# A change to a kernel

A Trainium2 kernel in Tile. Each change is traced through the code before it is run; then its result is given, and at the end why.

## The inputs

From the reference program:

~~~python
D_MODEL = 1024
BATCH = 1
SEQ = 1024
DEPTH = 1
DEC_BATCH = 8
DEC_SEQ = 1
PAST_LEN = 8192
PAGE_SIZE = 128
N_MEM = 256
RWKV_HEAD = 64
RWKV_HEADS = D_MODEL // RWKV_HEAD
RWKV_WIDTH = RWKV_HEADS * RWKV_HEAD
DECAY_LORA = 64
AAA_LORA = 64
GATE_LORA = 128
RWKV_PROJ = 3 * RWKV_WIDTH + DECAY_LORA + AAA_LORA + GATE_LORA
GN_EPS = 64e-5
LRU_WIDTH = D_MODEL
LRU_BLOCKS = 16
LRU_BLOCK = LRU_WIDTH // LRU_BLOCKS
CONV_WIDTH = 4
LRU_C = 8.0
N_BRANCH = 2
PROJ_WIDTH = RWKV_PROJ + 2 * LRU_WIDTH + N_BRANCH * D_MODEL
XA_HEADS = 4
XA_HEAD = D_MODEL // XA_HEADS
D_FF = 2816
DN_ALPHA = (2.0 * DEPTH) ** 0.25
DN_BETA = (8.0 * DEPTH) ** -0.25
LN_EPS = 1e-5
kernel_name = "hybrid_rwkv7_rglru_gated_decoder_step"
F32 = jnp.float32
~~~

The reference program's inputs, by name, type and shape:

~~~text
x_prompt: float32 [1, 1024, 1024]
x_sample: float32 [8, 1, 1024]
mem_prompt: float32 [1, 256, 1024]
cache_mem_k: float32 [1, 8, 256, 4, 256]
cache_mem_v: float32 [1, 8, 256, 4, 256]
state_rwkv: float32 [1, 8, 16, 64, 64]
state_rwkv_shift: float32 [1, 8, 3328]
state_lru: float32 [1, 8, 1024]
state_conv: float32 [1, 8, 3, 1024]
ln_g: float32 [1, 4, 1024]
ln_b: float32 [1, 4, 1024]
ffn1_wi: float32 [1, 1024, 5632]
ffn1_wo: float32 [1, 2816, 1024]
ffn2_wi: float32 [1, 1024, 5632]
ffn2_wo: float32 [1, 2816, 1024]
w_in: float32 [1, 1024, 7424]
shift_mu: float32 [1, 3328]
decay_w0: float32 [1, 1024]
decay_w2: float32 [1, 64, 1024]
aaa_a0: float32 [1, 1024]
aaa_a2: float32 [1, 64, 1024]
gate_g2: float32 [1, 128, 1024]
k_k: float32 [1, 1024]
k_a: float32 [1, 1024]
r_k: float32 [1, 16, 64]
gn_g: float32 [1, 1024]
gn_b: float32 [1, 1024]
conv_w: float32 [1, 4, 1024]
conv_b: float32 [1, 1024]
lru_wr: float32 [1, 16, 64, 64]
lru_br: float32 [1, 1024]
lru_wi: float32 [1, 16, 64, 64]
lru_bi: float32 [1, 1024]
lru_lambda: float32 [1, 1024]
w_mix_out: float32 [1, 1024, 1024]
xa_wq: float32 [1, 1024, 1024]
xa_wk: float32 [1, 1024, 1024]
xa_wv: float32 [1, 1024, 1024]
xa_wo: float32 [1, 1024, 1024]
~~~

## The kernel

This version passes the check below. Parts that the changes do not touch are left out, as marked.

~~~python
import itertools
import math
from contextlib import ExitStack
from types import SimpleNamespace
import concourse.bass as bass
import concourse.tile as tile
from concourse import mybir
from concourse._compat import with_exitstack
F32 = mybir.dt.float32
F32R = mybir.dt.float32r
AF = mybir.ActivationFunctionType
ALU = mybir.AluOpType
PSUM = bass.MemoryType.PSUM
D = 1024
NP = 1024
NS = 8
NT = NP + NS
DFF = 2816
KT = D // 128
# ... lines 20 to 24 left out
CH3 = [(0, 344), (344, 344), (688, 344)]
# ... lines 26 to 63 left out
def more_weights(S, ctx, raw=3, hl=3):
    for seq, nm, n, x in (("rawseq", "wraw", 1, raw), ("hlseq", "whl", 3, hl)):
        xp = ctx.enter_context(S.tc.tile_pool(name="x" + nm, bufs=x))
        S.hlx = xp
        setattr(S, seq, itertools.cycle([xp] * x + [getattr(S, nm)] * n))
def raw_tile(S):
    return next(S.rawseq).tile([128, 2 * HN], F32, tag="raw", name="raw")
def split_half(S, src, nm="w", hp=None, view=lambda t: t, to=None):
    nc = S.nc
    raw = raw_tile(S)[:, :512]
    S.wdma.dma_start(out=view(raw), in_=src)
    if to is None:
        hp = hp or next(S.hlseq)
        to = [hp.tile([128, 512], F32R, tag=nm + x, name=nm + x) for x in "hl"]
    hi, lo = to
    nc.scalar.activation(out=hi, in_=raw, func=AF.Identity)
    nc.vector.tensor_tensor(out=lo, in0=raw, in1=hi.bitcast(F32), op=ALU.subtract)
    return hi, lo
def load_split(S, src, nm="w", hp=None):
    return [split_half(S, src[:, 512 * i:512 * i + 512], nm, hp) for i in range(2)]
def ahead(S, src):
    S.rawseq = itertools.cycle([S.wraw])
    S.ahead = load_split(S, src, hp=S.whl)
# ... lines 87 to 91 left out
    wh, wl = w
    nc.tensor.matmul(ps, wh, xh, start=first, stop=False)
    nc.tensor.matmul(ps, wh, xl, start=False, stop=False)
    nc.tensor.matmul(ps, wl, xh, start=False, stop=last)
def gemm_tile(S, ps, w, xh, xl, c0, n, kt=KT):
# ... lines 97 to 110 left out
def ln_finish(S, st, li, c0, n, final=None, keep=None):
    S.pend.append((c0, c0 + n))
    return ln_stream(S, st, li, c0, n, final, keep)
def ln_stream(S, st, li, c0, n, final, keep):
# ... lines 115 to 129 left out
    for k in range(KT):
        d = acc[:, k, c0:c0 + n]
        nc.vector.tensor_tensor(out=d, in0=d, in1=mu[:, :n], op=ALU.subtract)
        sq.append(S.lnp.tile([128, 344], F32, tag="lnq", name="lnq", bufs=3))
# ... lines 134 to 175 left out
class UpForms:
    def __init__(self, S, ctx):
        self.S = S
        pool = ctx.enter_context(S.tc.tile_pool(name="ft", bufs=1))
        self.T = {i: [pool.tile([128, 4, 2 * HN], F32R, name="T%d%s" % (i, x)) for x in "hl"] for i in (2, 3, 4)}
        self.tmp = ctx.enter_context(S.tc.tile_pool(name="ftt", bufs=2))
    def build(self):
        S = self.S
        nc, acc = S.nc, S.acc
        sub = lambda o, a, b, by=nc.vector: by.tensor_tensor(out=o, in0=a, in1=b, op=ALU.subtract)
        for p in range(2):
            yield from settled(S, 2 * HN * p, 2 * HN)
            N1, N2 = (slice(2 * HN * p + HN * i, 2 * HN * p + HN * i + HN) for i in range(2))
            N = slice(HN * p, HN * p + HN)
            to = lambda i, k: [t[:, k, N] for t in self.T[i]]
# ... lines 191 to 204 left out
        S = self.S
# ... lines 206 to 213 left out
        c0 = 2 * HN * p + HN * c
        return [t[:, r + k, c0:c0 + HN] for t in (self.S.HH, self.S.HL)]
def ffn(S, octx, wi, wo, li, src, pre=(), final=None, keep=None, after=None):
    nc, tc = S.nc, S.tc
    HID = S.dram.tile([JT, 128, NT], F32, name="HID%d" % li)
    with ExitStack() as ctx:
# ... lines 220 to 226 left out
        X = UpForms(S, uctx)
        tmp = pool(uctx, "ftmp", 2)
# ... lines 229 to 255 left out
        def left(j):
# ... lines 257 to 264 left out
            def parts(x):
                hp = next(S.hlseq)
                to = [hp.tile([128, 512], F32R, tag="w" + y, name="w" + y) for y in "hl"]
# ... lines 268 to 323 left out
        hd, wt = {}, {}
        S.hlseq = itertools.cycle([S.whl] * 2 + [S.hlx] * 2)
        def loads(js, to=None):
            for j in js:
                hd[j] = to() if to else (S.HH[:, j % KT, :], S.HL[:, j % KT, :])
                for p in range(2):
                    N = slice(2 * HN * p, 2 * HN * p + 2 * HN)
# ... lines 331 to 336 left out
        S.norms = Norms(S, octx)
        hlast = pool(ctx, "fhl", 3)
        xw = pool(ctx, "fwo", 5)
        S.hlseq = itertools.cycle([S.hlx] * 2 + [xw] * 2 + [S.whl] * 3 + [xw] * 3 + [S.hlx] * 2)
# ... lines 341 to 353 left out
        def down_last(js, ni, st):
            for m in range(KT):
                down_tile(js, m, ni, st)
                yield
        banks = itertools.cycle([ps])
        last = lambda: [hlast.tile([128, NT], F32R, tag="h" + x, name="h" + x) for x in "hl"]
        for g, js in enumerate(groups[:-1]):
            loads(groups[g + 1], last if g + 2 == len(groups) else None)
            for m in range(KT):
                for ni in range(3):
                    down_tile(js, m, ni)
            if 2 <= g < 6:
                for k in (2 * g - 4, 2 * g - 3):
                    for p in range(2):
                        a = S.acc[:, k, 2 * HN * p:2 * HN * p + 2 * HN]
                        x = raw_tile(S)
                        nc.sync.dma_start(out=x, in_=src[k, :, 2 * HN * p:2 * HN * p + 2 * HN])
# ... lines 371 to 374 left out
        for ni in range(3):
            st = SimpleNamespace()
            weave((down_last(groups[-1], ni, st), KT), *pre)
            pre = [(ln_finish(S, st, li, *CH3[ni], final, keep), LN_STEPS)]
    return pre
def setup(ctx, tc, I):
    nc = tc.nc
    S = SimpleNamespace(tc=tc, nc=nc, pend=[])
    S.const = ctx.enter_context(tc.tile_pool(name="const", bufs=1))
    S.hp = ctx.enter_context(tc.tile_pool(name="hp", bufs=1))
    S.wraw = ctx.enter_context(tc.tile_pool(name="wraw", bufs=1))
    S.whl = ctx.enter_context(tc.tile_pool(name="whl", bufs=3))
    S.wdma = nc.sync
    S.dram = ctx.enter_context(tc.tile_pool(name="dram", bufs=1, space=bass.MemoryType.DRAM))
    S.ones_d = S.const.tile([128, 128], F32, name="ones_d")
    nc.vector.memset(S.ones_d, 1.0 / D)
    S.lng = S.const.tile([128, 4, KT], F32, name="lng")
    S.lnb = S.const.tile([128, 4, KT], F32, name="lnb")
    nc.sync.dma_start(out=S.lng, in_=I["ln_g"])
    nc.sync.dma_start(out=S.lnb, in_=I["ln_b"])
    S.mhalf = S.const.tile([128, 8], F32, name="mhalf")
    nc.vector.memset(S.mhalf, -0.5)
    S.ident = S.const.tile([128, 128], F32, name="ident")
    nc.sync.dma_start(out=S.ident, in_=I["cst"][:, 0:128])
    S.HH = S.hp.tile([128, KT, NT], F32R, name="HH")
    S.HL = S.hp.tile([128, KT, NT], F32R, name="HL")
    return S
def load_x(S, xT, c0, n):
    nc = S.nc
    S.pend.append((c0, c0 + n))
    def stream():
        for k in range(KT):
# ... lines 407 to 409 left out
            nc.vector.tensor_tensor(out=S.HL[:, k, c0:c0 + n], in0=a, in1=S.HH[:, k, c0:c0 + n].bitcast(F32),
                                    op=ALU.subtract)
# ... lines 412 to 414 left out
class Norms:
    def __init__(self, S, ctx):
        self.ctx = ctx.enter_context(ExitStack())
        pool = lambda name, **k: self.ctx.enter_context(S.tc.tile_pool(name=name, side="right", **k))
        S.acc = pool("acc", bufs=1).tile([128, KT, NT], F32, name="acc")
        S.lnp = pool("lnp", bufs=1)
        ps = pool("lnps", bufs=2, space=PSUM)
        S.lnps = lambda: ps.tile([128, 512], F32, tag="ln", name="ln")
    def close(self):
# ... lines 424 to 432 stand in the diff
    STT = lambda o, a, s, b, op0, op1: nc.vector.scalar_tensor_tensor(out=o, in0=a, scalar=s, in1=b, op0=op0,
                                                                    op1=op1)
    TSC = lambda o, a, s1, s2, op0, op1: nc.vector.tensor_scalar(out=o, in0=a, scalar1=s1, scalar2=s2, op0=op0,
                                                               **({"op1": op1} if op1 is not None else {}))
    ACT = lambda o, a, f=AF.Identity, **kw: nc.scalar.activation(out=o, in_=a, func=f, **kw)
    half = (slice(0, 64), slice(64, 128))
    with ExitStack() as ctx:
        cp = ctx.enter_context(tc.tile_pool(name="mc", bufs=1))
        dr = ctx.enter_context(tc.tile_pool(name="mdr", bufs=2, space=DRAM))
# ... lines 442 to 444 left out
        psg = lambda n: pst("g", n, 2)
        psi = lambda n: pst("m", n, 1)
        psm = lambda n: pst("m", n, 1)
        pss = lambda n: pst("sc", n, 2)
# ... lines 449 to 454 left out
        for i, t in enumerate((mask, ones1, ones64)):
# ... lines 456 to 459 left out
        V = {nm: vec[:, i, :] for i, nm in enumerate(
            ("w0", "a0", "kk", "ka", "rk", "gng", "gnb", "cb", "br", "bi", "lam", "cw0", "cw1", "cw2", "cw3"))}
# ... lines 462 to 466 left out
        TSC(oka, V["ka"], -0.5, 1.0, ALU.mult, ALU.add)
        hv = {}
        for nm in ("w0", "a0", "ka", "br", "bi"):
            hv[nm] = cp.tile([128, 8], F32, name="h" + nm)
            TSC(hv[nm], V[nm], 0.5, None, ALU.mult, None)
# ... lines 472 to 474 left out
        ACT(sa, V["lam"], AF.Abs)
# ... lines 476 to 478 left out
        TTo(sa, sa, sb, ALU.mult)
        TTo(sb, sa, sa, ALU.mult)
        nc.vector.memset(sd, 1.0 / 17)
        for q in (15, 13, 11, 9, 7, 5, 3, 1):
            TTo(sd, sd, sb, ALU.mult)
            TSC(sd, sd, 1.0 / q, None, ALU.add, None)
        STT(sa, sa, 2.0, sd, ALU.mult, ALU.mult)
        TSC(sb, V["lam"], -1.0, 0.0, ALU.mult, ALU.max)
        TTo(sa, sa, sb, ALU.add)
        TSC(sp8, sa, 4.0, None, ALU.mult, None)
        TSC(nsp8, sa, -4.0, None, ALU.mult, None)
        shs = cp.tile([128, 26, 8], F32, name="shs")
        nc.sync.dma_start(out=shs, in_=I["shift"])
        lst = cp.tile([128, 8, 8], F32, name="lst")
        nc.sync.dma_start(out=lst, in_=I["lru"])
        cst = cp.tile([128, 8, 3, 8], F32, name="cst")
        nc.sync.dma_start(out=cst, in_=I["conv"])
        TTs = [cp.tile([128, 8, 64], F32, name="TT%d" % i) for i in range(2)]
# ... lines 497 to 513 stand in the diff
        def tiles(p):
            return ((p, GR, AF.Identity, 1.0), (8 + p, GK, AF.Identity, 1.0), (16 + p, GV, AF.Identity, 1.0),
                    (26 + p, GL, AF.Identity, 1.0), (34 + p, GE, AF.Gelu_apprx_tanh, 1.0), (50 + p, G1, AF.Tanh, 0.5),
                    (42 + p, G0, AF.Tanh, 0.5))
        def ends(p, early):
            for i in range(3 if early else 0):
                nc.sync.dma_start(out=O["shift"][:, 8 * i + p, :], in_=GD[p][:, i, NP - 1:NT])
            if not early:
# ... lines 522 to 539 stand in the diff
            ep_ = c2.enter_context(tc.tile_pool(name="lorae", bufs=2))
            lps = c2.enter_context(tc.tile_pool(name="lorap", bufs=6, space=PSUM))
            psl = lambda n: lps.tile([128, 512], F32, tag="g", name="g")[:, :n]
            R = [lp.tile([128, 1 + NT], F32, name="LR%d" % i) for i in range(2)]
            X = [lp.tile([128, NT], F32, name="LX%d" % i) for i in range(2)]
            L = [[lp.tile([128, NT], F32R, name="L%s%d" % (x, i)) for x in "HL"] for i in range(2)]
            def low_in(i, w, cs):
                for c0, n in cs:
                    q = psl(n)
                    yield from cols(w, c0, n, q)
                    ACT(R[i][:, 1 + c0:1 + c0 + n], q)
                    ACT(X[i][:, c0:c0 + n], q, scale=omu[:, 24 + i:25 + i])
            def first():
                w = [S.ahead] + [load_split(S, I["w_in"][mt]) for mt in (25, *(x[0] for x in tiles(0)[:2]))]
                for cs in ([c] for c in CH3):
                    for i in range(2):
                        yield from low_in(i, w[i], cs)
                    for i in range(2):
                        yield from project(0, *tiles(0)[i], w[2 + i], cs, psl, lp)
            def low_out():
                for i in range(2):
                    r, x, (xh, xl) = R[i], X[i], L[i]
                    m1 = mu[:, 24 + i:25 + i]
                    nc.vector.memset(r[:, 0:1], 0.0)
                    STT(x[:, 0:NP], r[:, 0:NP], m1, x[:, 0:NP], ALU.mult, ALU.add)
                    STT(x[:, NP:NT], shs[:, 24 + i, :], m1, x[:, NP:NT], ALU.mult, ALU.add)
                    nc.sync.dma_start(out=O["shift"][:, 24 + i, :], in_=r[:, NP:NT + 1])
# ... lines 567 to 571 left out
                    TTo(xl, x, xh.bitcast(F32), ALU.subtract)
                    yield
                    yield
                for p in range(S.npairs):
# ... lines 576 to 580 left out
                    TTo(ll, lw, lh.bitcast(F32), ALU.subtract)
                    for c0, n in CH3:
                        t = ep_.tile([128, 3, 344], F32, tag="t", name="t")[:, :, :n]
                        for i, (P_, x) in enumerate(((half[0], 0), (half[1], 0), (slice(0, 128), 1))):
# ... lines 585 to 593 left out
                        nc.sync.dma_start(out=GD[p][:, GZ:GA + 1, c0:c0 + n], in_=t[:, 0:2])
                        nc.sync.dma_start(out=GD[p][:, GG, c0:c0 + n], in_=t[:, 2])
                        yield
            def rest():
                for p, i in ((0, 2), (1, 0), (1, 1), (1, 2)):
                    x = tiles(p)[i]
                    yield from project(p, *x, load_split(S, I["w_in"][x[0]]), CH3, psl, lp)
                    if i == 2:
                        ends(p, True)
                ready.update((p, i) for p in range(2) for i in range(3))
# ... lines 604 to 616 stand in the diff
        def inv_norm(sq, ob, c, op, q, r, tag, wait=2):
            q = q.rearrange("p (t h) -> p t h", h=2)
            for t in range(2):
                nc.tensor.matmul(q[:, t, :], sq[:, 128 * t:128 * t + 128], ob, start=True, stop=True)
            v = tmp(tag, 4, 2)
            TSC(v, q.rearrange("p t h -> p (t h)"), c, None, op, None)
            nc.gpsimd.tensor_tensor(out=v, in0=v, in1=mhalf[:, 0:4], op=ALU.pow)
            ACT(sq.rearrange("p (g c) -> p g c", c=64), v.unsqueeze(2).to_broadcast([128, 4, 64]))
            for _ in range(wait):
# ... lines 626 to 631 left out
        def stage(U, i):
            p, n, P, st = U.p0 + i, U.n, Ps[U.p0 + i], U.st
            col = lambda t: t[:, p:p + 1]
            c0, w = NCW[n]
            assert all((p, j) in ready for j in range(3))
            R = ta.tile([128, 3, 265], F32, tag="R", name="R", bufs=1)
            if n == 0:
                nc.vector.memset(R[:, :, 0:1], 0.0)
                nc.sync.dma_start(out=R[:, :, 1:1 + w], in_=GD[p][:, 0:3, 0:w])
            else:
                nc.sync.dma_start(out=R[:, :, 0:1 + w], in_=GD[p][:, 0:3, c0 - 1:c0 + w])
            za = ta.tile([128, 2, 264], F32, tag="za", name="za", bufs=1)
            nc.sync.dma_start(out=za[:, :, :w], in_=GD[p][:, GZ:GA + 1, c0:c0 + w])
            xs = []
            for j in range(3):
                x = tmp("x%d" % j)[:, :w]
                mt = 8 * j + p
                ACT(x, R[:, j, 1:1 + w], scale=omu[:, mt:mt + 1])
                STT(x[:, 0:256], R[:, j, 0:256], mu[:, mt:mt + 1], x[:, 0:256], ALU.mult, ALU.add)
                if n == 3:
                    STT(x[:, 256:264], shs[:, mt, :], mu[:, mt:mt + 1], x[:, 256:264], ALU.mult, ALU.add)
                xs.append(x)
                yield
            xr, xk, xv = xs
            sg, a = za[:, 0, :w], za[:, 1, :w]
            ku, s2 = tmp("ku")[:, :w], tmp("s2")[:, :w]
            ACT(ku, xk, scale=col(V["kk"]))
            ACT(s2, ku, AF.Square)
            yield
            rs = yield from inv_norm(s2[:, 0:256], ob1, 1e-24, ALU.max, psm(4), lambda: psm(256), "ivs")
            ept = tmp("ep")
            va = ept[:, :w]
            if n == 3:
                P.sv = t1.tile([128, 6, 8], F32, tag="sv", name="sv", bufs=4)
                P.sg = t1.tile([128, 3, 8], F32, tag="sg", name="sg", bufs=4)
                nc.vector.tensor_copy(out=P.sv[:, 3, :], in_=ku[:, 256:264])
                nc.vector.tensor_copy(out=P.sv[:, 4, :], in_=a[:, 256:264])
            TTo(ku[:, 0:256], ku[:, 0:256], rs, ALU.mult)
            ACT(va, a, scale=col(hv["ka"]), bias=col(oka))
            TTo(xk, xk, va, ALU.mult)
            STT(a[:, 0:256], a[:, 0:256], 1.0, ku[:, 0:256], ALU.add, ALU.mult)
            yield
            STT(s2, xk, col(V["rk"]), xr, ALU.mult, ALU.mult)
# ... lines 675 to 685 stand in the diff
            nc.vector.tensor_tensor_scan(out=cs, data0=rst, data1=sg[:, 0:256], initial=0.0, op0=ALU.mult,
                                         op1=ALU.add)
            cs3 = c3(cs)
            nc.vector.tensor_copy(out=ref[:, 4 * n:4 * n + 4], in_=cs3[:, :, 31])
            TTo(cs3, cs3, ref[:, 4 * n:4 * n + 4].unsqueeze(2).to_broadcast([128, 4, 64]), ALU.subtract)
            nc.vector.tensor_copy(out=dend[:, 4 * n:4 * n + 4], in_=cs3[:, :, 63])
            if n == 3:
                for j, t in ((0, xr), (2, xk), (5, xv)):
                    nc.vector.tensor_copy(out=P.sv[:, j, :], in_=t[:, 256:264])
                ACT(P.sv[:, 1, :], sg[:, 256:264], AF.Exp, scale=-C0)
            yield
            sgm = sg[:, 0:256]
            TTo(sgm, cs, sgm, ALU.subtract)
            ACT(ep, cs, AF.Exp, scale=-C0)
            ACT(cs, cs, AF.Exp, scale=C0)
# ... lines 701 to 703 left out
            BN = ta.tile([128, 4, 3, 64], F32, tag="BN", name="BN")
            STT(AR[:, :, 0, :], c3(ku), -1.0, c3(sgm), ALU.mult, ALU.mult)
            TTo(AR[:, :, 1, :], c3(xr), c3(ep), ALU.mult)
            STT(BN[:, :, 0, :], c3(a), 0.5, c3(cs), ALU.mult, ALU.mult)
            TTo(BN[:, :, 1, :], c3(xk), c3(cs), ALU.mult)
            yield
            nc.gpsimd.tensor_copy(out=BN[64:128, :, 2, :], in_=BN[64:128, :, 0, :])
            SC, BK, QZ = [], [], U.QZ[:, i]
            bn = lambda h, c: BN[half[h], c, h:h + 2, :].rearrange("p x s -> p (x s)")
            q = [pss(512).rearrange("p (c t) -> p c t", t=128) for _ in range(2)]
            for c in range(4):
                for h in range(2):
                    nc.tensor.matmul(q[h][:, c, :], bn(h, c), AR[half[h], c, :, :].rearrange("p x s -> p (x s)"),
                                     start=True, stop=True)
            for h in range(2):
                sc = st.tile([128, 4, 128], F32, tag="SC%d" % h, name="SC%d" % h)
                TTo(sc, q[h], mask.unsqueeze(1).to_broadcast([128, 4, 128]), ALU.mult)
                for b in range(2):
                    r0 = 64 * h + 32 * b
                    nc.sync.dma_start(out=U.D1[b, h, 4 * i:4 * i + 4].rearrange("c s t -> s c t"),
                                      in_=sc[r0:r0 + 32, :, 32 * b:32 * b + 32])
                ACT(U.L21[64 * h:64 * h + 32, 4 * i:4 * i + 4, :], sc[64 * h:64 * h + 32, :, 32:64])
                SC.append(sc)
                yield
            q = [pss(256).rearrange("p (c t) -> p c t", t=64) for _ in range(2)]
            for c in range(4):
                for h in range(2):
                    nc.tensor.transpose(q[h][:, c, :], bn(h, c), ident[half[h], half[h]])
            for h in range(2):
                bk = st.tile([128, 4, 64], F32, tag="BK%d" % h, name="BK%d" % h)
                ACT(bk, q[h])
                BK.append(bk)
# ... lines 736 to 739 left out
            for c2 in range(2):
                for h in range(2):
                    ACT(QZ[half[1 - h], c2::2, h, :], q[half[c2], :, 64 * h:64 * h + 64])
            if n == 0:
                for h in range(2):
                    nc.vector.memset(QZ[half[h], 0, h, :], 0.0)
            U.AR.append(AR)
            U.SC.append(SC)
            U.BK.append(BK)
        def inverse(U):
            TT = U.TT
            iv = ta.tile([128, 32, 32], F32, tag="iv", name="iv")
# ... lines 752 to 754 left out
            tq = ta.tile([128, 8, 32], F32, tag="tq", name="tq")
            pr = ta.tile([128, 256], F32, tag="pr", name="pr")
            nc.sync.dma_start(out=tq, in_=I["cst"][:, 768:1024].rearrange("p (a b) -> p a b", b=32))
            for i in range(1, 32):
# ... lines 759 to 761 left out
                nc.vector.tensor_reduce(out=tq[:, 0:m, i], in_=pv, axis=mybir.AxisListType.X, op=ALU.add)
# ... lines 763 to 768 left out
            TB = ta.tile([128, 4, 32], F32, tag="TB", name="TB")
            for h in range(2):
                for b in range(2):
                    r0 = 64 * h + 32 * b
                    nc.sync.dma_start(out=TT[r0:r0 + 32, :, 32 * b:32 * b + 32], in_=D2[b, h].rearrange("c s i -> s c i"))
                    nc.sync.dma_start(out=TB[r0:r0 + 32], in_=D2[1, h, b::2].rearrange("c s i -> s c i"))
            for _ in range(17):
                yield
            TN = ta.tile([128, 8, 32], F32, tag="TN", name="TN")
            M1 = ta.tile([128, 256], F32, tag="pr", name="M1").rearrange("p (c s) -> p c s", s=64)
            q = psi(256).rearrange("p (c s) -> p c s", s=64)
            for h in range(2):
                B0 = slice(64 * h, 64 * h + 32)
                nc.vector.transpose(out=TN[B0], in_=TT[B0, :, 0:32])
                for c in range(0, 8, 2):
                    nc.tensor.matmul(q[half[h], c // 2, :], U.L21[B0, c:c + 2, :].rearrange("p c t -> p (c t)"),
                                     TN[B0, c:c + 2, :].rearrange("p c s -> p (c s)"), start=True, stop=True)
            yield
            TTo(M1, q, S.bd32.unsqueeze(1).to_broadcast([128, 4, 64]), ALU.mult)
            q = psi(128).rearrange("p (c s) -> p c s", s=32)
            for h in range(2):
                for c in range(4):
                    nc.tensor.matmul(q[half[h], c, :], M1[half[h], c, :], TB[half[h], c, :], start=True, stop=True)
            for h in range(2):
                for b in range(2):
                    r0 = 64 * h + 32 * b
                    ACT(TT[64 * h:64 * h + 32, b::2, 32:64], q[r0:r0 + 32])
            yield
            for i in range(2):
                for h in range(2):
                    ACT(U.SC[i][h][half[h], :, 0:64], U.AR[i][half[h], :, 0, :])
        def branch(p, n, P):
            col = lambda t: t[:, p:p + 1]
            c0, w = NCW[n]
            while (p, G1) not in ready:
                yield
            if n == 0:
                P.wg = ta.tile([128, 2, 128], F32, tag="wg", name="wg", bufs=2)
                nc.sync.dma_start(out=P.wg, in_=I["lruw"][p])
            wg = P.wg
            cb = tmp("cb", 267)
            if n == 0:
                nc.vector.memset(cb[:, 0:3], 0.0)
                nc.sync.dma_start(out=cb[:, 3:3 + w], in_=GD[p][:, GL, 0:w])
            else:
                nc.sync.dma_start(out=cb[:, 0:3 + w], in_=GD[p][:, GL, c0 - 3:c0 + w])
            ge = ta.tile([128, 2, 264], F32, tag="ge", name="ge")[:, :, :w]
            nc.sync.dma_start(out=ge, in_=GD[p][:, GE:G1 + 1, c0:c0 + w])
            xc = tmp("xc")[:, :w]
            ACT(xc, cb[:, 3:3 + w], scale=col(V["cw3"]), bias=col(V["cb"]))
            for j in range(3):
                STT(xc[:, 0:256], cb[:, j:j + 256], col(V["cw%d" % j]), xc[:, 0:256], ALU.mult, ALU.add)
                if n == 3:
                    STT(xc[:, 256:264], cst[:, p, j, :], col(V["cw%d" % j]), xc[:, 256:264], ALU.mult, ALU.add)
            yield
            gr, gi, th = tmp("gr")[:, :w], tmp("gi")[:, :w], tmp("cb", 267)[:, :w]
            for i, (g, b) in enumerate(((gr, "br"), (gi, "bi"))):
                q = psm(w)
                nc.tensor.matmul(q, wg[:, i, :], xc, start=True, stop=True)
                ACT(g, q, AF.Tanh, scale=0.5, bias=col(hv[b]))
                yield
            ACT(th, gr, AF.Tanh, scale=col(sp8), bias=col(sp8))
            ACT(gr, gr, AF.Exp, scale=col(nsp8), bias=col(nsp8))
            yield
            STT(gi, gi, 1.0, xc, ALU.add, ALU.mult)
            ACT(xc, gr, AF.Square)
            STT(th, xc, 1.0, th, ALU.add, ALU.mult)
# ... lines 836 to 844 stand in the diff
            P.hl = tmp("hl", 9, 4)
            if n == 3:
                TTo(hs[:, 256:264], gr[:, 256:264], lst[:, p, :], ALU.mult)
                TTo(hs[:, 256:264], hs[:, 256:264], gi[:, 256:264], ALU.add)
                nc.vector.tensor_copy(out=P.hl, in_=hs[:, 255:264])
                nc.sync.dma_start(out=O["lru"][:, p, :], in_=P.hl)
            else:
                nc.vector.tensor_copy(out=P.hl[:, 0:1], in_=hs[:, 255:256])
                P.hl = P.hl[:, 0:1]
# ... lines 854 to 860 stand in the diff
            ACT(S.HH[:, k, c0:c0 + n], e)
            TTo(S.HL[:, k, c0:c0 + n], e, S.HH[:, k, c0:c0 + n].bitcast(F32), ALU.subtract)
# ... lines 863 to 872 stand in the diff
            nc.tensor.matmul(Y, ones64, ysb, start=True, stop=True)
            TTo(ysb, ysb, Y, ALU.subtract)
            ACT(sq, ysb, AF.Square)
            yield
# ... lines 877 to 890 stand in the diff
            else:
                assert "h" in ready
                direct(p, 256 * n, 256, ysb)
        def chain(U, V):
            n = U.n
            TT = U.TT
            scl = tmp("scl", 8, 2).rearrange("p (i c) -> p i c", c=4)
            TTo(scl, U.dend[:, :, 4 * n:4 * n + 4], U.ref[:, :, 4 * n + 1:4 * n + 5], ALU.add)
            ACT(scl, scl, AF.Exp, scale=-C0)
            Y = pst("y", 512, 2)
            Yc = Y.rearrange("p (i c t) -> p i c t", c=4, t=64)
            both = list(itertools.product(range(2), range(2)))
            for c in range(4):
                QZ, SC, BK, AR = U.QZ, U.SC, U.BK, U.AR
                ch = psc(384).rearrange("p (x i t) -> p x i t", i=2, t=64)
                pw, pu, pz = (ch[:, x] for x in range(3))
                for i, h in both:
                    nc.tensor.matmul(pw[half[h], i], SC[i][h][:, c, 0:64], QZ[:, i, c, h, :], start=i == 0, stop=i == 1)
                wsb = tmp("wsb", 128, 2).rearrange("p (i t) -> p i t", t=64)
                nc.vector.tensor_copy(out=wsb, in_=pw)
                yield
                for i, h in both:
                    nc.tensor.matmul(pu[half[h], i], TT[half[h], 4 * i + c, :], wsb[half[h], i], start=i == 0, stop=i == 1)
                for i, h in both:
                    nc.tensor.matmul(Yc[half[h], i, c, :], QZ[half[h], i, c, h, :], AR[i][half[h], c, 1, :], start=i == 0,
                                     stop=False)
                for i, h in both:
                    nc.tensor.matmul(pz[half[h], i], ident[half[h], half[h]], QZ[half[h], i, c, h, :], start=i == 0,
                                     stop=False)
                nc.vector.tensor_copy(out=QZ[half[0], :, c, 0, :], in_=pu[half[0]])
                ACT(QZ[half[1], :, c, 1, :], pu[half[1]])
                yield
                for i, h in both:
                    nc.tensor.matmul(pz[half[h], i], BK[i][h][:, c, :], QZ[:, i, c, h, :], start=False, stop=i == 1)
                for i, h in both:
                    nc.tensor.matmul(Yc[half[h], i, c, :], QZ[:, i, c, h, :], SC[i][h][:, c, 64:128], start=False,
                                     stop=i == 1)
                if n == 3 and c == 3:
                    sf = tmp("sf", 128).rearrange("p (i t) -> p i t", t=64)
                    dst = [sf[half[h]] for h in range(2)]
                elif c == 3:
                    dst = [V.QZ[half[h], :, 0, h, :] for h in range(2)]
                else:
                    dst = [QZ[half[h], :, c + 1, h, :] for h in range(2)]
                for h in range(2):
                    TTo(dst[h], pz[half[h]], scl[half[h], :, c:c + 1].to_broadcast([64, 2, 64]), ALU.mult)
                if c < 3:
                    yield
            if n == 3:
                for i in range(2):
                    nc.sync.dma_start(out=O["prwkv"][U.p0 + i], in_=sf[:, i])
            yield itertools.chain(*(post(U.p0 + i, n, Y[:, 256 * i:256 * i + 256]) for i in range(2))), 14
        def samples_a(p, P):
            sv, sg = P.sv, P.sg
            nc.sync.dma_start(out=sg[:, 1, :], in_=GD[p][:, GG, NP:NT])
            v = tmp("v8", 8, 4, t1)
            ACT(v, sv[:, 3, :], AF.Square)
# ... lines 948 to 953 left out
            TTo(sv[:, 3, :], sv[:, 3, :], v, ALU.mult)
            STT(sv[:, 4, :], sv[:, 4, :], 1.0, sv[:, 3, :], ALU.add, ALU.mult)
            q = psm(128)[0:40]
            nc.tensor.transpose(q, sv[:, 0:5, :].rearrange("p j b -> p (j b)"), ident)
            s = tmp("gsq", 256)[0:40, 0:128]
            ACT(s, q)
            P.T3 = dr.tile([40, 128], F32, tag="T3", name="T3")
            nc.sync.dma_start(out=P.T3, in_=s)
        def samples_b(p, P):
            y, T3 = tmp("y8", 8, 4, t1), P.T3
            P.y8 = y
            sv = P.sv
# ... lines 966 to 1000 stand in the diff
            e0 = tmp("e0", 8, 4, t1)
            nc.sync.dma_start(out=e0, in_=GD[p][:, G0, NP:NT])
            while len(P.lm) < 4:
                yield
            v = tmp("w8", 8, 4, t1)
            q = psm(8)
            nc.tensor.matmul(q, ones64, y, start=True, stop=True)
            TTo(y, y, q, ALU.subtract)
            ACT(v, y, AF.Square)
# ... lines 1010 to 1013 left out
            nc.gpsimd.tensor_tensor(out=v, in0=v, in1=mhalf, op=ALU.pow)
            STT(sg[:, 1, :], e0, 1.0, sg[:, 1, :], ALU.add, ALU.mult)
            yield
            yield
            STT(y, y, col(V["gng"]), v, ALU.mult, ALU.mult)
            STT(y, y, col(V["gnb"]), sg[:, 0, :], ALU.add, ALU.add)
            STT(y, y, 0.5, sg[:, 1, :], ALU.mult, ALU.mult)
            STT(y, sg[:, 2, :], 0.5, y, ALU.mult, ALU.add)
            if p < S.npairs - 2:
                nc.sync.dma_start(out=MG[p, :, NP:NT], in_=y)
# ... lines 1024 to 1033 stand in the diff
                                      256 * j < c0 + n):
                            yield
                        e = tmp("ev", 344, 2)[:, :n]
                        nc.sync.dma_start(out=e, in_=MG[k, :, c0:c0 + n])
# ... lines 1038 to 1044 stand in the diff
        def out_last(n, w, st_, tags=(("g", 2),)):
            c0, n = NCW[n]
            tags = itertools.cycle(tags)
            nc.sync.dma_start(out=S.acc[:, :, c0:c0 + n], in_=HD[:, :, c0:c0 + n].rearrange("m p c -> p m c"))
            for m in range(KT):
                tag, bufs = next(tags)
                q = pst(tag, n, bufs)
                for i in range(2):
                    k = KT - 2 + i
                    mm3(nc, q, wblock(w[i], m), S.HH[:, k, c0:c0 + n], S.HL[:, k, c0:c0 + n], i == 0, i == 1)
# ... lines 1055 to 1058 left out
                STT(a, q, 1.0 / ALPHA, a, ALU.mult, ALU.add)
                ln_stat_step(S, st_, m, c0, n)
                yield
        S.bd32 = cp.tile([128, 64], F32, name="bd32")
        nc.sync.dma_start(out=S.bd32, in_=I["cst"][:, 1024:1088])
        Ps = []
        units = []
        def stage_unit(t):
            g, n = divmod(t, 4)
            U = SimpleNamespace(p0=2 * g, n=n, TT=TTs[t % 2], AR=[], SC=[], BK=[])
            if n == 0:
# ... lines 1070 to 1076 stand in the diff
            U.QZ = U.st.tile([128, 2, 4, 2, 64], F32, tag="QZ", name="QZ", bufs=bufs)
            U.L21 = ta.tile([128, 8, 32], F32, tag="L21", name="L21", bufs=2)
            U.D1 = dr.tile([2, 2, 8, 32, 32], F32, tag="D1", name="D1")
            units.append(U)
            for i in range(2):
                yield from stage(U, i)
            for i in range(2 if n == 3 else 0):
                yield from samples_a(U.p0 + i, Ps[U.p0 + i])
        def branches(ts):
            for t in ts:
                for i in range(2):
                    p = 2 * (t // 4) + i
                    yield from branch(p, t % 4, Ps[p])
        def part(g, n):
            yield from itertools.islice(g, n)
        def pairs_of(f, g):
# ... lines 1093 to 1099 stand in the diff
        for t in range(nu):
            g, n = divmod(t, 4)
            s = [(chain(units[t - 1], units[t]), 13)] if t else []
            s.append((inverse(units[t]), 52))
            if t + 1 < nu:
                s.append((stage_unit(t + 1), 40 if n == 2 else 34))
            to = nu if t == nu - 1 else t
# ... lines 1107 to 1121 stand in the diff
                         view=lambda t: t.rearrange("p (m c) -> p m c", c=128)) for i in range(2)]
             for k in (KT - 2, KT - 1)]
        sts = [SimpleNamespace() for _ in NCW]
        norm = lambda n: (ln_finish(S, sts[n], 1, *NCW[n]), LN_STEPS)
        def early():
            for n in range(2):
                yield from out_last(n, w, sts[n])
                yield norm(n)
        kps = ctx.enter_context(tc.tile_pool(name="kps", bufs=1, space=PSUM))
        mem = memory_kv(S, ctx, I, O, lambda n: kps.tile([128, 512], F32, tag="kv", name="kv")[:, :n])
        weave((chain(units[-1], None), 45), (early(), 43), (part(mem, 35), 20))
# ... lines 1133 to 1138 left out
def memory_kv(S, ctx, I, O, psg):
    nc, tc = S.nc, S.tc
    S.KD = S.dram.tile([8, 128, 256], F32, name="KD")
    S.VD = S.dram.tile([2, 128, 1024], F32, name="VD")
    pool = ctx.enter_context(tc.tile_pool(name="kp", bufs=2))
    mp = ctx.enter_context(tc.tile_pool(name="kmp", bufs=1))
    mh, ml = (mp.tile([128, KT, 256], F32R, name=nm) for nm in ("memh", "meml"))
    for k in range(KT):
        t = pool.tile([128, 256], F32, tag="mi", name="mi")
        nc.sync.dma_start(out=t, in_=I["memT"][128 * k:128 * k + 128, :])
        nc.scalar.activation(out=mh[:, k], in_=t, func=AF.Identity)
        nc.vector.tensor_tensor(out=ml[:, k], in0=t, in1=mh[:, k].bitcast(F32), op=ALU.subtract)
        if k % 2:
            yield
    for m in range(8):
        w = load_split(S, I["wk"][m])
        q = psg(256)
        for k in range(KT):
            mm3(nc, q, wblock(w, k), mh[:, k], ml[:, k], k == 0, k == KT - 1)
            if k == 3:
                yield
        t = pool.tile([128, 256], F32, tag="mi", name="mo")
# ... lines 1161 to 1164 left out
    for c in range(4):
        q = psg(512).rearrange("p (t c) -> p t c", c=256)
        for kp in range(4):
            wh, wl = split_half(S, I["wv"][4 * c + kp])
            for k, t in itertools.product(range(2), range(2)):
                T, C = slice(128 * t, 128 * t + 128), slice(256 * k, 256 * k + 256)
                k = 2 * kp + k
                mm3(nc, q[:, t], (mh[:, k, T], ml[:, k, T]), wh[:, C], wl[:, C], k == 0 and t == 0, k == KT - 1 and t == 1)
            yield
        for i in range(2):
            t = pool.tile([128, 256], F32, tag="mi", name="vo")
            nc.scalar.activation(out=t, in_=q[:, i], func=AF.Identity)
            for to in (S.VD, O["mv"]):
                nc.sync.dma_start(out=to[i, :, 256 * c:256 * c + 256], in_=t)
        yield
def attention(S, I, li, pre, after, keep):
    nc, tc = S.nc, S.tc
    SCL = 1.0 / 16.0
    with ExitStack() as ctx:
        ps = ctx.enter_context(tc.tile_pool(name="aps", bufs=1, space=PSUM))
        more_weights(S, ctx, 1, 5)
        op = ctx.enter_context(tc.tile_pool(name="ao", bufs=5))
        qp = ctx.enter_context(tc.tile_pool(name="aq", bufs=4))
        dr = ctx.enter_context(tc.tile_pool(name="adr", bufs=2, space=bass.MemoryType.DRAM))
        kv = ctx.enter_context(tc.tile_pool(name="akv", bufs=2))
        t1 = ctx.enter_context(tc.tile_pool(name="at", bufs=1))
# ... lines 1191 to 1193 left out
        def split(h, l, src):
            nc.scalar.activation(out=h, in_=src, func=AF.Identity)
# ... lines 1196 to 1199 left out
        def softmax(s, np_, tag):
# ... lines 1201 to 1204 left out
            sm = t1.tile([128, 1], F32, tag="sm" + tag, name="sm", bufs=4)[0:np_]
# ... lines 1206 to 1233 left out
        def attend(h):
            (kh, vh), (kl, vl) = ((t[:, 0], t[:, 1]) for t in KV[h])
            for n in range(4):
                qh, ql = Q[h][n]
                ph, pl = (t1.tile([128, 2, 256], F32R, tag=x, name=x) for x in ("ph", "pl"))
                ps_ = []
                for t in range(2):
                    T = slice(128 * t, 128 * t + 128)
# ... lines 1242 to 1247 left out
                for t in range(2):
                    T = slice(128 * t, 128 * t + 128)
# ... lines 1250 to 1297 left out
        def down(hs, n, w, st=None, tags=(("g", 2),)):
# ... lines 1299 to 1352 left out
    S = setup(ctx, tc, I)
# ... lines 1354 to 1356 left out
    S.npairs = 8
    nc.sync.dma_start(out=O["conv2"], in_=I["conv"][:, :, 1:3, :])
    S.norms = Norms(S, ctx)
# ... lines 1360 to 1378 left out
    I = {}
# ... lines 1380 to 1384 left out
    I["w_in"] = mtiles(inp["w_in"][0])
    I["w_mix"] = mtiles(inp["w_mix_out"][0])
# ... lines 1387 to 1424 left out
def _unlayout(o):
# ... lines 1426 to 1436 left out
    sc = np.concatenate([c2, cv[3:][:, None]], 1)[None]
# ... lines 1438 to 1447 left out
    I = {k[3:-5]: nc.dram_tensor(k, v.shape, _mybir.dt.from_np(v.dtype), kind="ExternalInput").ap()
         for k, v in arrays.items()}
# ... lines 1450 to 1455 left out
~~~

## The check

Each version is built for the chip and then run in the instruction-level simulator with its race detector on. The run must end, and the outputs must be finite and agree with the reference within bounds. A version can fail by a data race, a semaphore race, a deadlock, NaN or inf, wrong values, a read of memory that it has not written, or a refusal by the build. The simulator fills memory that was never written with NaN and refuses most reads of bytes that still belong to an earlier tile. Tile gives a tile its slot at its first write; tiles of one tag take their slots in the order in which the code first writes them, while other ready work may be reordered; a deadlock over slots is found when the kernel is built.

## Change 1, to the kernel above

~~~diff
--- before.py
+++ after.py
@@ -424,9 +424,9 @@
         self.ctx.close()
 NCW = [(0, 256), (256, 256), (512, 256), (768, 264)]
 DRAM = bass.MemoryType.DRAM
-GR, GK, GV, GZ, GA, GL, GE, G1, G0, GG = range(10)
+GR, GK, GV, GZ, GA, GL, GE, G1, G0, GG, GB, GM = range(12)
 FILL = [42] * 11 + [37] * 5
-LATE = ("ev", "ref", "dend", "scl", "sm", "wsb", "sf", "ysb", "gsq", "ivc", "bv", "lm")
+LATE = ("ev", "ref", "dend", "scl", "sm", "wsb", "sf", "ysb", "gsq", "ivc", "lm")
 def mixer(octx, S, I, O, MG, HD, pre):
     nc, tc = S.nc, S.tc
     TTo = lambda o, a, b, op: nc.vector.tensor_tensor(out=o, in0=a, in1=b, op=op)
@@ -497,17 +497,19 @@
         for t in TTs:
             nc.gpsimd.memset(t, 0.0)
         FD = S.dram.tile([8, 128, NT], F32, name="FD")
-        GD = [S.dram.tile([128, 10, NT], F32, name="GD%d" % p) for p in range(8)]
+        GD = [S.dram.tile([128, 12, NT], F32, name="GD%d" % p) for p in range(8)]
         def cols(w, c0, n, q, kt=KT):
             yield from settled(S, c0, n)
             for k in range(kt):
                 mm3(nc, q, wblock(w, k), S.HH[:, k, c0:c0 + n], S.HL[:, k, c0:c0 + n], k == 0, k == kt - 1)
                 if k % 2:
                     yield
-        def project(p, mt, gi, func, sc, w, cs, psg, pool):
+        def project(p, mt, gi, func, sc, w, cs, psg, pool, then=None):
             for c0, n in cs:
                 q = psg(n)
                 yield from cols(w, c0, n, q)
+                if then and c0 < CH3[2][0]:
+                    then()
                 e = pool.tile([128, 344], F32, tag="ev", name="ev", bufs=2)[:, :n]
                 ACT(e, q, func, scale=sc)
                 nc.sync.dma_start(out=GD[p][:, gi, c0:c0 + n], in_=e)
@@ -522,18 +524,26 @@
                 nc.sync.dma_start(out=O["conv"][:, p, :], in_=GD[p][:, GL, NP - 3:NT])
         ready = set()
         def gemms():
+            todo = []
             for g in range(S.npairs // 2):
-                ps_ = (2 * g, 2 * g + 1)
-                for xs, early in (((0, 1, 2), True), ((3, 4, 5), False), ((6,), False)):
-                    if g or not early:
-                        for p in ps_:
-                            for x in (tiles(p)[i] for i in xs):
-                                yield from project(p, *x, load_split(S, I["w_in"][x[0]]), CH3, psg, t1)
-                                ready.add((p, x[1]))
-                            if 6 not in xs:
-                                ends(p, early)
+                for xs in ((0, 1, 2), (3, 4, 5), (6,)):
+                    if g or xs[0]:
+                        todo += [(p, tiles(p)[i], i) for p in (2 * g, 2 * g + 1) for i in xs]
+            src = [I["w_in"][x[0]] for _, x, _ in todo] + [I["w_mix"][m] for m in range(KT)]
+            W = [[] for _ in src]
+            queue = itertools.chain(((W[j], x[:, 512 * i:512 * i + 512]) for j, x in enumerate(src) for i in range(2)))
+            def load():
+                for to, x in itertools.islice(queue, 1):
+                    to.append(split_half(S, x))
+            load()
+            load()
+            for j, (p, x, i) in enumerate(todo):
+                yield from project(p, *x, W[j], CH3, psg, t1, load)
+                ready.add((p, x[1]))
+                if i in (2, 5):
+                    ends(p, i == 2)
             ready.add("h")
-            yield from out_proj()
+            yield from out_proj(W[len(todo):], load)
         with ExitStack() as c2:
             more_weights(S, c2, 3, 6)
             lp = c2.enter_context(tc.tile_pool(name="lora", bufs=1))
@@ -604,13 +614,14 @@
             weave((first(), 31), *pre)
             weave((low_out(), 29), (rest(), 49))
         S.norms.close()
-        S.rawseq, S.hlseq = itertools.cycle([S.wraw]), itertools.cycle([S.whl])
         pools.update(dict.fromkeys(("g", "ch", "y"), ctx.enter_context(tc.tile_pool(name="mps", bufs=1, space=PSUM))))
         st0 = ctx.enter_context(tc.tile_pool(name="mst", bufs=2))
         t1 = ctx.enter_context(tc.tile_pool(name="mt", bufs=1))
         actx = ctx.enter_context(ExitStack())
         stages = itertools.cycle([(st0, 1)] + [(actx.enter_context(tc.tile_pool(name="msa", bufs=4)), 2)] * 2)
         ta = actx.enter_context(tc.tile_pool(name="ma", bufs=1))
+        S.rawseq = itertools.cycle([S.wraw])
+        S.hlseq = itertools.cycle([S.whl] * 3 + [actx.enter_context(tc.tile_pool(name="mwhl", bufs=1))])
         pools.update(dict.fromkeys(("i", "m", "sc"), actx.enter_context(tc.tile_pool(name="mpa", bufs=1, space=PSUM))))
         def tmp(tag, n=264, bufs=1, pool=None):
             return (pool or (t1 if tag in LATE else ta)).tile([128, n], F32, tag=tag, name=tag, bufs=bufs)
@@ -675,11 +686,11 @@
             yield
             pb = psm(w)
             nc.tensor.matmul(pb, ones1, s2, start=True, stop=True)
-            bv = tmp("bv", 256, 8)
+            bv = tmp("bv", 256, 2)
             TTo(bv, xv[:, 0:256], pb[:, 0:256], ALU.mult)
+            nc.sync.dma_start(out=GD[p][:, GB, c0:c0 + 256], in_=bv)
             if n == 3:
                 TTo(P.sg[:, 0, :], xv[:, 256:264], pb[:, 256:264], ALU.mult)
-            P.bv.append(bv)
             yield
             cs, ep = tmp("cs")[:, :256], ept[:, :256]
             ref, dend = U.ref[:, i], U.dend[:, i]
@@ -836,9 +847,7 @@
             ACT(th, th, AF.Sqrt)
             yield
             STT(gi, gi, 0.5, th, ALU.mult, ALU.mult)
-            S.lm_live += 1
-            assert S.lm_live <= 4
-            hs = tmp("lm", 264, 4)
+            hs = tmp("lm", 264, 2)
             nc.vector.tensor_tensor_scan(out=hs[:, 0:256], data0=gr[:, 0:256], data1=gi[:, 0:256],
                                          initial=0.0 if n == 0 else P.hl, op0=ALU.mult, op1=ALU.add)
             yield
@@ -854,7 +863,8 @@
             hs = hs[:, :w]
             TTo(hs, hs, ge[:, 0], ALU.mult)
             STT(hs, ge[:, 1], 1.0, hs, ALU.add, ALU.mult)
-            P.lm.append(hs)
+            nc.sync.dma_start(out=GD[p][:, GM, c0:c0 + 256], in_=hs[:, 0:256])
+            P.lm.append(n)
             if n == 3:
                 nc.vector.tensor_copy(out=P.sg[:, 2, :], in_=hs[:, 256:264])
         def direct(k, c0, n, e):
@@ -863,10 +873,10 @@
         def post(p, n, Y):
             col = lambda t: t[:, p:p + 1]
             c0, P = NCW[n][0], Ps[p]
-            while (p, G0) not in ready:
-                yield
-            tg = t1.tile([128, 2, 256], F32, tag="tg", name="tg")
-            nc.sync.dma_start(out=tg, in_=GD[p][:, G0:GG + 1, c0:c0 + 256])
+            while (p, G0) not in ready or n not in P.lm:
+                yield
+            tg = t1.tile([128, 4, 256], F32, tag="tg", name="tg")
+            nc.sync.dma_start(out=tg, in_=GD[p][:, G0:GM + 1, c0:c0 + 256])
             ysb, sq = tmp("ysb", 256, 1), tmp("gsq", 256)
             ACT(ysb, Y)
             yield
@@ -877,14 +887,11 @@
             rs = yield from inv_norm(sq, ob64, GN_EPS, ALU.add, Y[:, 0:4], lambda: Y, "ivc", 1)
             STT(ysb, ysb, col(V["gng"]), rs, ALU.mult, ALU.mult)
             yield
-            STT(ysb, ysb, col(V["gnb"]), P.bv[n][:, 0:256], ALU.add, ALU.add)
+            STT(ysb, ysb, col(V["gnb"]), tg[:, 2], ALU.add, ALU.add)
             STT(tg[:, 0], tg[:, 0], 1.0, tg[:, 1], ALU.add, ALU.mult)
             yield
-            while len(P.lm) <= n:
-                yield
             STT(ysb, ysb, 0.5, tg[:, 0], ALU.mult, ALU.mult)
-            STT(ysb, P.lm[n][:, 0:256], 0.5, ysb, ALU.mult, ALU.add)
-            S.lm_live -= 1
+            STT(ysb, tg[:, 3], 0.5, ysb, ALU.mult, ALU.add)
             if p < S.npairs - 2:
                 nc.sync.dma_start(out=MG[p, :, 256 * n:256 * n + 256], in_=ysb)
                 ready.add(("mg", p, n))
@@ -966,35 +973,37 @@
             b8 = lambda t: t.unsqueeze(2).to_broadcast([128, 4, 64])
             for b0 in (0, 4):
                 B = slice(b0, b0 + 4)
-                s_, t_ = (ta.tile([128, 4, 64], F32, tag=x, name=x) for x in ("ws", "wt"))
+                s_ = ta.tile([128, 4, 64], F32, tag="ws", name="ws")
                 nc.sync.dma_start(out=s_, in_=I["srwkv"][p].rearrange("p (b k) -> p b k", k=64)[:, B])
                 def row(j):
+                    t = ta.tile([128, 4, 64], F32, tag="wt", name="wt", bufs=2)
                     for h in range(2):
-                        nc.sync.dma_start(out=t_[half[h]], in_=T3[8 * j + b0:8 * j + b0 + 4, 64 * h:64 * h + 64].unsqueeze(
+                        nc.sync.dma_start(out=t[half[h]], in_=T3[8 * j + b0:8 * j + b0 + 4, 64 * h:64 * h + 64].unsqueeze(
                             0).to_broadcast([64, 4, 64]))
-                    return t_
+                    return t
                 yb = y[:, B]
-                row(3)
-                yield
-                TTo(t_, s_, t_, ALU.mult)
-                nc.vector.tensor_reduce(out=yb, in_=t_, axis=mybir.AxisListType.X, op=ALU.add)
+                r3 = row(3)
+                r1 = row(1)
+                yield
+                yield
+                TTo(r3, s_, r3, ALU.mult)
+                nc.vector.tensor_reduce(out=yb, in_=r3, axis=mybir.AxisListType.X, op=ALU.add)
+                r4 = row(4)
                 TSC(yb, yb, 0.5, None, ALU.mult, None)
-                row(1)
-                yield
-                TTo(s_, s_, t_, ALU.mult)
-                row(4)
-                yield
-                TTo(t_, t_, b8(yb), ALU.mult)
-                TTo(s_, s_, t_, ALU.subtract)
-                row(2)
-                yield
-                TTo(t_, t_, b8(sv[:, 5, B]), ALU.mult)
-                TTo(s_, s_, t_, ALU.add)
+                TTo(s_, s_, r1, ALU.mult)
+                r2 = row(2)
+                yield
+                yield
+                TTo(r4, r4, b8(yb), ALU.mult)
+                TTo(s_, s_, r4, ALU.subtract)
+                r0 = row(0)
+                TTo(r2, r2, b8(sv[:, 5, B]), ALU.mult)
+                TTo(s_, s_, r2, ALU.add)
                 nc.sync.dma_start(out=O["srwkv"][p].rearrange("p (b k) -> p b k", k=64)[:, B], in_=s_)
-                row(0)
-                yield
-                TTo(t_, s_, t_, ALU.mult)
-                nc.vector.tensor_reduce(out=yb, in_=t_, axis=mybir.AxisListType.X, op=ALU.add)
+                yield
+                yield
+                TTo(r0, s_, r0, ALU.mult)
+                nc.vector.tensor_reduce(out=yb, in_=r0, axis=mybir.AxisListType.X, op=ALU.add)
         def samples_c(p, P):
             col = lambda t: t[:, p:p + 1]
             y, sg = P.y8, P.sg
@@ -1024,10 +1033,9 @@
                 ready.add(("mg", p, 4))
             else:
                 direct(p, NP, NS, y)
-        def out_proj():
+        def out_proj(W, load):
             kt = KT - 2
             for m in range(KT):
-                w_ = load_split(S, I["w_mix"][m])
                 for c0, n in CH3:
                     for k in range(kt) if m == 0 else ():
                         while not all(("mg", k, j) in ready for j in range(5) if c0 < (NT if j == 4 else 256 * j + 256) and
@@ -1038,7 +1046,9 @@
                         direct(k, c0, n, e)
                         yield
                     q = psg(n)
-                    yield from cols(w_, c0, n, q, kt)
+                    yield from cols(W[m], c0, n, q, kt)
+                    if c0 < CH3[2][0]:
+                        load()
                     e = tmp("ev", 344, 2)[:, :n]
                     ACT(e, q, scale=1.0 / ALPHA)
                     nc.sync.dma_start(out=FD[m, :, c0:c0 + n], in_=e)
@@ -1070,7 +1080,7 @@
                 U.ref = tmp("ref", 34, 2).rearrange("p (i c) -> p i c", i=2)
                 U.dend = tmp("dend", 32, 2).rearrange("p (i c) -> p i c", i=2)
                 nc.vector.memset(U.ref[:, :, 16:17], 0.0)
-                Ps.extend(SimpleNamespace(bv=[], lm=[]) for _ in range(2))
+                Ps.extend(SimpleNamespace(lm=[]) for _ in range(2))
             else:
                 U.ref, U.dend = units[-1].ref, units[-1].dend
             U.st, bufs = next(stages)
@@ -1093,7 +1103,7 @@
             for i in range(2):
                 yield from f(2 * g + i, Ps[2 * g + i])
         nu = 2 * S.npairs
-        nbr = S.lm_live = 0
+        nbr = 0
         late_steps = []
         fill = gemms()
         rounds(13, [(stage_unit(0), 34), (part(fill, 42), 42)], late_steps, True)
@@ -1107,15 +1117,19 @@
             if to > nbr:
                 s.append((branches(range(nbr, to)), 12 * (to - nbr)))
                 nbr = to
-            if n == 3:
-                s.append((pairs_of(samples_b, g), 21))
-            elif n == 1 and g:
+            if t == nu - 1:
+                s.append((pairs_of(samples_b, g), 25))
+            elif n == 3 or (n == 0 and t):
+                p = (t - 1) // 2 if n == 0 else 2 * g
+                s.append((samples_b(p, Ps[p]), 13))
+            if n == 1 and g:
                 s.append((pairs_of(samples_c, g - 1), 10))
             s.append((part(fill, FILL[t]) if t < nu - 1 else fill, FILL[t]))
             rounds(13, s, late_steps, t < nu - 1)
         weave(pairs_of(samples_c, S.npairs // 2 - 1))
         actx.close()
         S.norms = Norms(S, octx)
+        more_weights(S, ctx, 2, 1)
         wp = ctx.enter_context(tc.tile_pool(name="wmix", bufs=4))
         fp = ctx.enter_context(tc.tile_pool(name="fmix", bufs=2))
         w = [[split_half(S, I["w_mix"][4 * i:4 * i + 4, :, 128 * k:128 * k + 128].rearrange("m p c -> p m c"), hp=wp,
~~~

### Trace

1. Hunks in the diff's order.
 - `range(12)` adds planes GB=10 and GM=11; "bv" leaves `LATE`.
 - `GD` grows to 12 planes; `project` gains `then`, called after `cols` and before `ACT(e, q)`.
 - `gemms` becomes a flat `todo` with half-weight prefetch (`W`, `queue`, `load`).
 - `hlseq` becomes `[S.whl] * 3` plus new pool `mwhl` in `actx`.
 - `bv` has 2 buffers in `ta` and is sent to GB; `lm` has 2 buffers and is sent to GM; `P.lm` holds numbers.
 - `post` reads four planes into `tg` and waits for `n in P.lm` at its start.
 - `samples_b` uses `wt` with 2 buffers and 12 yields.
 - `out_proj(W, load)` takes prefetched weights.
 - `samples_b` calls are spread over rounds; `more_weights(S, ctx, 2, 1)` is added after `actx.close()`.

2. Plane order. G0=8, GG=9, GB=10, GM=11, so `G0:GM+1` is four planes and matches `tg` `[128, 4, 256]`. `tg[:, 2]` is bv and `tg[:, 3]` is lm, as the two changed STT lines use them. All planes lie inside 12.

3. Who writes these bytes before `post` reads them? GB columns c0..c0+255 are written in `stage`, which traces unit t before `chain(units[t])` and its post. GM is written just before `P.lm.append(n)`, and `post` yields while `n not in P.lm`. G0 is guarded by `(p, G0) not in ready`. GG comes from `low_out`, which the weave before `S.norms.close()` traces. The read spans 256 columns, and both new writes span 256. The Trainium skill's DMA page says that a DMA which reads what another wrote needs the first one's completion semaphore; GD is a tracked DRAM tile, and all these accesses go through it in trace order, so the wait is generated.

4. Can the earlier wait in `post` stop the trace? Unit t-1's branch runs in round t (`to = t`), beside `chain(units[t - 1])`, whose last yield hands over the post. At t=1: branches(0). At t=8: branches(7). At t=15: `to = 16`, branches 14 and 15. The branch does not depend on post: its only wait is `(p, G1)`, and gemms supplies it. Without a cycle, post only yields. The body of `rounds` is left out.

5. Y has 2 slots. Does the later start of post matter? Y of unit t+1 reuses the slot of Y of unit t-1. Branch t-1 is traced in round t and chain t+1 in round t+2, so the post has round t+1. The printed rounds leave it room.

6. Buffers `lm` and `bv`. In `branch`, `hs` is last read by the GM DMA and, for n=3, by the copy to `P.sg`. `P.hl` is a copy in its own tile. Branches run one after another, so no reader keeps a third `hs` alive and 2 slots suffice. Each `bv` is read only by its DMA. `samples_c` tests `len(P.lm) < 4`; four numbers are appended. No yield lies between the append and the `P.sg[:, 2, :]` copy, so it cannot slip in early.

7. The queue. `itertools.chain(generator)` yields the generator's own tuples `(W[j], slice)`; `islice(queue, 1)` takes one, or none at the end. Halves 0 and 1 load first. Project j appends half 2j+2 after the chunk at 0 and half 2j+3 after the chunk at 344; 688 fails `c0 < CH3[2][0]`. So `W[j]` holds two pairs when project j begins, the form of `load_split`. The last project fills the first `w_mix` entry; each m fills the next, and m=7 finds the queue empty.

8. Weight slots. Pools cycle whl, whl, whl, mwhl. Half 4 takes half 0's slot, half 5 half 1's, half 6 half 2's, half 7 half 3's in mwhl. Half 2j+2 needs half 2j-2, last read by project j-1, whose three chunks are all traced. Half 2j+3 needs half 2j-1, likewise free. Is the load between the matmuls and `ACT(e, q)` a cycle? Its ACT waits on a DMA into `wraw`, whose only earlier users in `mixer` are previous splits; the DMA does not wait on this q. It costs time only.

9. Order of projects. For g=0, `if g or xs[0]` drops (0, 1, 2) as before; `ends` is called at i=2 and i=5, as in the removed code. The conv read of GL follows its projection.

10. `samples_b`, two wt slots A and B. r3 takes A, r1 takes B. r4 needs A, and r3's last reader is the `tensor_reduce` traced before `row(4)`. r2 needs B, after `TTo(s_, s_, r1)`. r0 needs A, after the subtract of r4, while r2 stays in B and is read next. The second b0 finds B free after r2 and A free after the reduce of r0. Arithmetic order is unchanged: T3 rows 3, 1, 4, 2, 0. The new s_ load follows the last s_ read.

11. Which pairs run? t=3: p=0; t=4: (4-1)//2=1; t=7: 2; t=8: 3; t=11: 4; t=12: 5; t=15: both 6 and 7. Each runs once. `samples_c` for g-1 comes at t=5, 9, 13, after them. The next T3 tiles are written by `stage_unit(7)` at t=6, after samples_b(1) at t=4; sv, sg and y8 with 4 buffers also cover this.

12. Space during the rounds: bv -8192 and lm -2112 and tg +2048 give -8256 in `mt`; bv +2048, wt +1024, mwhl +4096. Net -1088 bytes, so it shrinks.

13. Space after `actx.close()`. Taking HN = 258 (four quarters of 1032; its line is left out), raw is 2064 bytes, and with padding to 32 bytes 2080, twice 4160. One wh and one wl add 4096. The sum is 8256, against 8256 saved in `mt`: net zero against the passing layout. The tail fits if the former one did.

14. Tail weights. `load_split` in `memory_kv` takes halves from one xwhl and three whl slots; each m holds two, and the reuse distance is four. `raw` cycles over three slots. Does a closed pool stay in the sequence? `attention` calls `more_weights(S, ctx, 1, 5)` near its start and replaces both; lines 1133 to 1138 are left out.

15. Operands. New accesses are DMAs between SBUF and DRAM and DVE reads of SBUF tiles; none puts DMA or GpSimd on PSUM.

16. Weighing. No fault was found. The riskiest new access is the read of GB and GM in `post`; `while (p, G0) not in ready or n not in P.lm` with the tracked GD tile closes it. Next is the tail space, equal to the byte. The version is expected to pass; the residual risk lies in the tail and in the unseen `rounds`.

Verdict before the run: it passes the check (chance of passing: 85 in 100).

### Result

The version passed the check. It also gave the right result on a Trainium2 chip.

## Why change 1 passed

A near version deadlocked:

~~~text
DeadlockException: Deadlock detected!
Tile ws_24355 (needed by I-24356, InstDMACopy from kernel.py::977) is waiting for a slot of tag 'ws' (without tag= or offset=, a tile's tag is its name) of pool 'ma' (bufs=1); all of that tag's slots are held by ws_24346.
Tile wt_24463 (needed by I-24464, InstDMACopy from kernel.py::981) is waiting for a slot of tag 'wt' (without tag= or offset=, a tile's tag is its name) of pool 'ma' (bufs=2); all of that tag's slots are held by wt_24357, wt_24360.
[cut]
~~~

From that version to this one:

~~~diff
--- before.py
+++ after.py
@@ -1118,8 +1118,9 @@
                 s.append((branches(range(nbr, to)), 12 * (to - nbr)))
                 nbr = to
-            if n == 3:
-                s.append((samples_b(2 * g, Ps[2 * g]), 13))
-            if (n == 0 and t) or t == nu - 1:
-                s.append((samples_b(2 * ((t - 1) // 4) + 1, Ps[2 * ((t - 1) // 4) + 1]), 13))
+            if t == nu - 1:
+                s.append((pairs_of(samples_b, g), 25))
+            elif n == 3 or (n == 0 and t):
+                p = (t - 1) // 2 if n == 0 else 2 * g
+                s.append((samples_b(p, Ps[p]), 13))
             if n == 1 and g:
                 s.append((pairs_of(samples_c, g - 1), 10))
~~~

The easiest place to break was `samples_b`. `ws` has one buffer in `ta` (pool 'ma') and `wt` has two, and one call keeps `s_` live through five rows. That holds only while one call is being traced.

With nu = 16, the calls are p = 0, 1, 2, 3, 4, 5 at t = 3, 4, 7, 8, 11, 12. At t = 15, `pairs_of(samples_b, g)` runs 6 and then 7 through `yield from`, so p=7 takes slots only after p=6's last access is in the code. The `elif` stops a second entry. The kernel before the change also used `pairs_of`.

The near version met both conditions at t = 15 and appended p=6 and p=7 as two woven streams. In its message, ws_24355 waits for ws_24346, and wt_24463 waits for wt_24357 and wt_24360. Likely the held `wt` tiles are the second call's r3 and r1. Their readers need ws_24355, while ws_24346 is freed only after the first call's later rows, of which wt_24463 is likely r4. That closes the cycle.

The deciding rule comes from the checker's slot rule and the message: a slot is reused only after its holder's last access, and first writes of one tag keep code order. That build gave no program, so nothing reached a chip. The passing version is also right on the chip.

The trace in hindsight. Steps 10 and 11 carry the pass, but only in part. Step 10 proves the `wt` rotation and the `ws` reload for one call. Step 11 finds "both 6 and 7" at t=15 without asking whether they interleave, and no step cites `pairs_of` as the serialising line. The riskiest place named, the GB and GM read in `post`, is not where the near version broke.

The byte sums recount: -1088 in the rounds, and 8256 against 8256 in the tail.

Steps 4 and 5 lean on the unseen `rounds`, step 13 on an HN not printed, step 14 on left-out lines. The pass settles the tail space and shows that the built order has no slot cycle.

To carry over. When a change splits or moves helper calls among woven streams, list every round in which two calls of the helper run together, the last round included. Check its tags' buffer counts against two live calls, or find the line that chains the calls.
